# A change to a kernel

A Trainium2 kernel in raw Bass. Each change is traced through the code before it is run; then its result is given, and at the end why.

## The inputs

From the reference program:

~~~python
D_MODEL = 1024
BATCH = 1
SEQ = 256
DEPTH = 2
GRID_W = 64
HEAD_DIM = 64
ATTN_HEADS = 8
ATTN_KV_HEADS = 2
ATTN_WIDTH = ATTN_HEADS * HEAD_DIM
KV_WIDTH = ATTN_KV_HEADS * HEAD_DIM
HY_HEADS = 4
HY_WIDTH = HY_HEADS * HEAD_DIM
HY_ORDER = 2
FN_GROUPS = 4
FN_WIDTH = FN_GROUPS * HEAD_DIM
D_MIX = ATTN_WIDTH + HY_WIDTH + FN_WIDTH
HY_PROJ = (HY_ORDER + 1) * HY_WIDTH
IN_COLS = ATTN_WIDTH + 2 * KV_WIDTH + HY_PROJ + FN_WIDTH
Q_BLOCK = 128
ROPE_THETA = 10000.0
SHORT_CONV = 3
HY_BANDS = 8
HY_POS_FEATS = 1 + 2 * HY_BANDS
HY_FILTER_WIDTH = 64
HY_FILTERS = HY_ORDER * 2 * HY_WIDTH
HY_FAST_DECAY_PCT = 0.3
HY_SLOW_DECAY_PCT = 1.5
HY_DECAY_TARGET = 1e-2
PEER_KEYS = 128
PEER_EXPERTS = PEER_KEYS * PEER_KEYS
PEER_HEADS = 8
PEER_DK = 256
PEER_TOPK = 16
PEER_TOKEN_BLOCK = 128
EPS = 1e-6
kernel_name = 'hybrid_attn_hyena_fnet_peer_encoder'
_drawn_inputs = setup_inputs
def setup_inputs(seed: int = 0) -> dict:
    key = jax.random.key(seed)
    ks = jax.random.split(key, 32)
    def nrm(k, shape, scale):
        return jax.random.normal(k, shape, jnp.float32) * scale
    def gain(k, shape):
        return 1.0 + 0.02 * jax.random.normal(k, shape, jnp.float32)
    return {
        'x': nrm(ks[0], (BATCH, SEQ, D_MODEL), 1.0),
        'norm1_g': gain(ks[1], (DEPTH, D_MODEL)),
        'w_in': nrm(ks[2], (DEPTH, D_MODEL, IN_COLS), D_MODEL ** -0.5),
        'q_norm_g': gain(ks[3], (DEPTH, HEAD_DIM)),
        'k_norm_g': gain(ks[4], (DEPTH, HEAD_DIM)),
        'hy_conv_w': nrm(ks[5], (DEPTH, SHORT_CONV, HY_PROJ), SHORT_CONV ** -0.5),
        'hy_conv_b': nrm(ks[6], (DEPTH, HY_PROJ), 0.02),
        'hy_w1': nrm(ks[7], (DEPTH, HY_POS_FEATS, HY_FILTER_WIDTH), HY_POS_FEATS ** -0.5),
        'hy_b1': nrm(ks[8], (DEPTH, HY_FILTER_WIDTH), 0.02),
        'hy_freq1': gain(ks[9], (DEPTH, HY_FILTER_WIDTH)),
        'hy_w2': nrm(ks[10], (DEPTH, HY_FILTER_WIDTH, HY_FILTER_WIDTH), HY_FILTER_WIDTH ** -0.5),
        'hy_b2': nrm(ks[11], (DEPTH, HY_FILTER_WIDTH), 0.02),
        'hy_freq2': gain(ks[12], (DEPTH, HY_FILTER_WIDTH)),
        'hy_w3': nrm(ks[13], (DEPTH, HY_FILTER_WIDTH, HY_FILTERS), HY_FILTER_WIDTH ** -0.5),
        'hy_bias': nrm(ks[14], (DEPTH, HY_ORDER, HY_WIDTH), 0.1),
        'fn_w': nrm(ks[15], (DEPTH, FN_GROUPS, HEAD_DIM, HEAD_DIM), HEAD_DIM ** -0.5),
        'fn_b': nrm(ks[16], (DEPTH, FN_WIDTH), 0.02),
        'mix_norm_g': gain(ks[17], (DEPTH, D_MIX)),
        'w_out': nrm(ks[18], (DEPTH, D_MIX, D_MODEL), D_MIX ** -0.5),
        'norm2_g': gain(ks[19], (DEPTH, D_MODEL)),
        'peer_w_query': nrm(ks[20], (DEPTH, D_MODEL, PEER_HEADS * PEER_DK), D_MODEL ** -0.5),
        'peer_sub_keys': nrm(ks[21], (DEPTH, 2, PEER_HEADS, PEER_KEYS, PEER_DK // 2), (PEER_DK // 2) ** -0.5),
        'peer_u': nrm(ks[22], (DEPTH, PEER_EXPERTS, D_MODEL), D_MODEL ** -0.5),
        'peer_v': nrm(ks[23], (DEPTH, PEER_EXPERTS, D_MODEL), PEER_HEADS ** -0.5),
        'final_g': gain(ks[24], (D_MODEL,)),
    }
def setup_inputs(seed=0):
    import zlib
    import numpy as np
    out = dict(_drawn_inputs(seed))
    spreads = {}
    factors = {'hy_freq2': 2.676, 'final_g': 2.815}
    for name, (base, spread) in spreads.items():
        noise = np.random.default_rng([zlib.crc32(name.encode()), seed]).standard_normal(out[name].shape)
        drawn = base * np.exp(spread * noise) if base else spread * noise
        out[name] = __import__('jax').numpy.asarray(drawn.astype(out[name].dtype))
    for name, factor in factors.items():
        out[name] = (out[name] * factor).astype(out[name].dtype)
    return out
~~~

## The kernel

This version passes the check below. Parts that the changes do not touch are left out, as marked.

~~~python
from contextlib import ExitStack
import concourse.bass as bass
from concourse import mybir
ALU = mybir.AluOpType
ACT = mybir.ActivationFunctionType
AX = mybir.AxisListType
F32 = mybir.dt.float32
F32R = mybir.dt.float32r
BF16 = mybir.dt.bfloat16
U32 = mybir.dt.uint32
P = 128
DEPTH = 2
SEQ = 256
D = 1024
TB = SEQ // P
DT = D // P
HEAD = 64
HEADS, KV_HEADS = 8, 2
# ... lines 19 to 22 left out
PH, KEYS, TOPK = 8, 128, 16
# ... lines 24 to 35 left out
KC = {"ident": 0, "iota": 128, "ones": 256, "cos": 384, "sin": 512, "neg_half": 640, "not_first": 641, "iota16": 642}
# ... lines 37 to 51 left out
XN = 19712
# ... lines 53 to 60 left out
B0, A0, O0, Q0, U0, V0, TILES = 0, 8, 16, 24, 40, 168, 296
OUT_ORDER = (6, 7, 0, 1, 2, 3, 4, 5)
EARLY = 48
# ... lines 64 to 66 left out
LO_POOL = 2 * (O0 + 8) + 2 * EARLY + 2 * GROUPS
LO_DVE = 2 * TILES - LO_POOL
UNIT_BANKS = (4, 6, 4, 6)
FNET_BANKS, ATTN_BANKS, HYENA_BANKS = ((4, 5), (6, 7)), ((1, 2), (3, 0)), ((4, 5), (6, 7))
# ... lines 71 to 76 left out
        self.sem, self.per_layer = sem, per_layer
def at(signal, layer, count):
    return signal.sem, layer * signal.per_layer + count
def hybrid_encoder(nc, x_in, w_proj, sub_keys, tab_u, tab_v, pvec, pmat, gain_qk, kconst, cfilter,
                   cdft, final_g, out):
    with ExitStack() as ctx:
        def sb(name, shape, dt=F32):
            return ctx.enter_context(nc.sbuf_tensor(name, shape, dt))
        def sig(name, per_layer):
            return Signal(ctx.enter_context(nc.semaphore(name)), per_layer)
        work = sb("work", [P, P, SEQ])
        x = sb("x", [P, TB, D])
        x_hl = sb("x_hl", [P, DT, 2, SEQ], F32R)
        raw = sb("raw", [P, 4, D])
        tab_hi = sb("tab_hi", [P, 2, D], F32R)
        tab_lo = sb("tab_lo", [P, 2, D], F32R)
# ... lines 93 to 101 left out
        dist_abs = sb("dist_abs", [P, 4, P])
        sums = sb("sums", [P, 2, 2, SEQ])
        ps = ctx.enter_context(nc.psum_tensor("ps", [P, 8, 512], F32))
        x_hi, x_lo = x_hl[:, :, 0, :], x_hl[:, :, 1, :]
        workf = work[:, :, :].rearrange("p j t -> p (j t)")
        onef = onehot[:, :, :].rearrange("p s c -> p (s c)")
        w_halves = w_words[:, :, :].bitcast(BF16).rearrange("p t (k e) -> p t k e", e=2)
        rows = [onehot[:, s, 0:8 * P].rearrange("p (t k c) -> p t k c", t=4, k=2) for s in range(2)]
# ... lines 110 to 115 stand in the diff
            return workf[:, start:start + n]
        ident = kc[:, KC["ident"]:KC["ident"] + P]
        iota = kc[:, KC["iota"]:KC["iota"] + P]
        ones = kc[:, KC["ones"]:KC["ones"] + P]
        cos_r = kc[:, KC["cos"]:KC["cos"] + TB * HEAD].rearrange("p (b d) -> p b d", b=TB)
# ... lines 121 to 123 left out
        def par(name, i=0, rows=P):
            return pv[0:rows, PV[name] + i:PV[name] + i + 1]
        ss = small[:, 0:2]
        rinv = small[:, 2:4]
        ss4 = small[:, 60:64]
# ... lines 129 to 160 left out
        xn = area(XN, 2048).rearrange("p (b d) -> p b d", b=TB)
# ... lines 162 to 190 left out
        best = onef[:, 1536:1792].rearrange("p (b h n) -> p b h n", b=TB, h=PH)
# ... lines 192 to 209 left out
        hi_done = sig("hi_done", 2 * TILES)
        lo_pool = sig("lo_pool", LO_POOL)
        lo_dve = sig("lo_dve", LO_DVE)
        half_used = sig("half_used", 2 * TILES)
# ... lines 214 to 226 left out
        f_scaled = sig("f_scaled", 1)
        spec_ready = sig("spec_ready", 4)
        part_done = sig("part_done", 4)
        spec_done = sig("spec_done", 1)
        rope_tab_done = sig("rope_tab_done", 1)
# ... lines 232 to 241 stand in the diff
        qkv_done = sig("qkv_done", TB)
        qk_sq = sig("qk_sq", 4)
        conv_done = sig("conv_done", 3)
        fold_done = sig("fold_done", 2)
        zT_ready = sig("zT_ready", 2)
# ... lines 247 to 279 left out
        out_added = sig("out_added", 12)
# ... lines 281 to 286 left out
        gate_exp = sig("gate_exp", 1)
# ... lines 288 to 315 left out
        def half(buf, n, h, width=512):
            return buf[:, n % buf.shape[1], h * width:(h + 1) * width]
# ... lines 318 to 327 left out
        def _(sp):
# ... lines 329 to 372 left out
            for l in range(DEPTH):
# ... lines 374 to 395 left out
                for n in range(4):
                    slot_free(U0 + n)
                    sp.dma_start(raw[:, n, :], tab_u[l, n, :, :]).then_inc(raw_in[n].sem, 16)
                def load_tile(j, table, signal, offset, s=None):
                    slot = j % 4 if s is None else s
                    sp.wait_ge(*at(signal, l, j * 2 + offset - 6))
                    sp.dma_start(raw[:, slot, :], table[l, j, :, :]).then_inc(raw_in[slot].sem, 16)
# ... lines 403 to 428 left out
            sp.wait_ge(*at(whi_done, DEPTH - 1, (8192 + D) // SEQ))
            sp.wait_ge(*at(wlo_done, DEPTH - 1, (8192 + D) // SEQ))
            sp.dma_start(area(8192, D), final_g[:, :]).then_inc(fg_in.sem, 16)
            for b in range(TB):
                for h in range(2):
                    col = slice(h * 512, (h + 1) * 512)
                    sp.wait_ge(fin.sem, 2 * b + h + 1)
                    sp.dma_start(out[b * P:(b + 1) * P, col], xn[:, b, col]).then_inc(out_written.sem, 16)
# ... lines 437 to 445 left out
        def _(pe):
            mm, tr = nc.tensor.matmul, nc.tensor.transpose
            pe.wait_ge(const_in.sem, 16)
            for l in range(DEPTH):
# ... lines 450 to 452 left out
                def keep_clock(n, bank):
                    for _ in range(n):
                        mm(ps[:, bank, 0:P], ident, ident, start=True, stop=True)
# ... lines 456 to 463 left out
                def filter_taps(m, banks):
                    pe.wait_ge(*at(params_in, m, 16 * PARAM_PIECES))
                    pe.wait_ge(*at(sine_done, m, 2))
                    for n in range(2):
                        for b in range(TB):
                            rows = slice(64 * b, 64 * (b + 1))
                            last = mm(ps[:, banks[b] + n, :], f_h2[rows, b * P:(b + 1) * P],
# ... lines 471 to 473 left out
                def filter_norm(m, bank):
                    pe.wait_ge(*at(filt_total, m, 1))
                    for n in range(4):
                        last = mm(ps[:, bank, n:n + 1], f_total[:, n * P:(n + 1) * P], ones[:, 0:1], start=True, stop=True)
                    last.then_inc(f_norm_ready.sem, 1)
                def filter_spectrum(n, bank):
                    m, src = ((hcos, f_sum), (hsin, f_dif))[n // 2]
                    mm(ps[:, bank, :], m[:, n % 2, :], src[:, n % 2, :, :], start=True, stop=True)\
                        .then_inc(spec_ready.sem, 1)
                def fnet_matrix(m, bank):
                    pe.wait_ge(*at(params_in, m, 16 * PARAM_PIECES))
                    for n, name in enumerate(("bc", "bs")):
                        last = mm(ps[:, bank, n * 256:(n + 1) * 256], fc[:, CF[name]:CF[name] + P],
                                  fm[:, PM["fw"]:PM["fw"] + 256], start=True, stop=True)
                    last.then_inc(fn_m_ready.sem, 1)
                def transpose_x(done, first):
                    for b in range(TB):
                        pe.wait_ge(*at(xn_done, l, done + b + 1))
                        for k in (0, 4, 1, 5, 2, 6, 3, 7):
                            last = tr(ps[:, first + k % 4, (k // 4) * 256 + b * P:(k // 4) * 256 + (b + 1) * P],
# ... lines 494 to 499 stand in the diff
                        for c in range(4 * h, 4 * h + 4):
                            if k == 0 and c in (2, 4):
                                pe.wait_ge(*at(part_done, l, 2 + c // 2))
                            if k == 0 and c == 6:
                                pe.wait_ge(*at(f_mean, l, 1))
                            bank = ps[:, c // 2, (c % 2) * 256:(c % 2) * 256 + 256]
                            col = slice((c % 4) * P, (c % 4 + 1) * P)
                            hi, lo = half(tab_hi, A0 + k, h)[:, col], half(tab_lo, A0 + k, h)[:, col]
                            mm(bank, hi, x_lo[:, k, :], start=(k == 0 and c % 2 == 0), stop=False,
                               skip_group_check=True)
                            mm(bank, hi, x_hi[:, k, :], start=False, stop=False, skip_group_check=True)
                            last = mm(bank, lo, x_hi[:, k, :], start=False, stop=(k == DT - 1), skip_group_check=True)
                        last.then_inc(half_used.sem, 1)
                def qkv(k):
                    pe.wait_ge(*at(h_hi, l, k + 1))
                    if k:
                        pe.wait_ge(*at(h_lo, l, k + 1))
                    for h in range(2):
                        in_halves(B0 + k, h)
                        hi, lo = half(tab_hi, B0 + k, h, 384), half(tab_lo, B0 + k, h, 384)
                        for b in range(TB):
                            tok = slice(b * P, (b + 1) * P)
                            bank = ps[:, 4 + 2 * b + h, 0:384]
                            mm(bank, x_hi[:, k, tok], lo, start=(k == 0), stop=False)
                            mm(bank, x_hi[:, k, tok], hi, start=False, stop=False)
                            if k == 0 and h == 0 and b == 0:
                                pe.wait_ge(*at(h_lo, l, 1))
                            last = mm(bank, x_lo[:, k, tok], hi, start=False, stop=(k == DT - 1))
                        last.then_inc(half_used.sem, 1)
                if l == 0:
# ... lines 530 to 541 left out
                    pe.wait_ge(*at(h_lo, l, DT))
# ... lines 543 to 566 left out
                pe.wait_ge(*at(h_lo, l, DT))
# ... lines 568 to 671 left out
                def output_tile(n, banks, before=None):
                    c, first, final = OUT_ORDER[n], n in (0, 2), n in (1, 5)
                    for h, b in ((h, b) for h in range(2) for b in range(TB)):
# ... lines 675 to 684 left out
                        if b == 1:
                            last.then_inc(half_used.sem, 1)
                def output_last():
                    for b in range(TB):
                        tok = slice(b * P, (b + 1) * P)
                        for n in (6, 7):
                            c = OUT_ORDER[n]
                            for h in range(2):
# ... lines 693 to 701 left out
                                if b == 1:
                                    last.then_inc(half_used.sem, 1)
# ... lines 704 to 741 left out
                for n in range(3, 6):
                    output_tile(n, ATTN_BANKS)
                pe.wait_ge(*at(out_added, l, 4))
                pe.wait_ge(*at(hyena_sq, l, 1))
                group_sums(4, 6, HYENA_SUMS)
# ... lines 747 to 757 stand in the diff
                    for h in range(2):
                        in_halves(Q0 + n, h)
                        for c in range(4):
                            tile = part * 8 + h * 4 + c
                            bank = ps[:, tile // 2, (tile % 2) * 256:(tile % 2) * 256 + 256]
                            col = slice(c * P, (c + 1) * P)
                            hi, lo = half(tab_hi, Q0 + n, h)[:, col], half(tab_lo, Q0 + n, h)[:, col]
                            mm(bank, hi, x_hi[:, k, :], start=(k == 0 and c % 2 == 0), stop=False,
                               skip_group_check=True)
                            mm(bank, lo, x_hi[:, k, :], start=False, stop=False, skip_group_check=True)
                            if n == 0 and h == 0 and c == 0:
                                pe.wait_ge(*at(h_lo, l, DT + 1))
                            last = mm(bank, hi, x_lo[:, k, :], start=False, stop=(k == DT - 1), skip_group_check=True)
                        last.then_inc(half_used.sem, 1)
                pe.wait_ge(*at(subk_in, l, 16))
                pe.wait_ge(*at(query_act, l, 4))
                for part, b in ((0, 0), (0, 1), (1, 0), (1, 1)):
# ... lines 775 to 778 left out
                    for c in range(8 * part, 8 * part + 8):
                        last = mm(ps[:, 4 * b + c // 4, (c % 4) * P:(c % 4 + 1) * P],
# ... lines 781 to 783 left out
                def u_tile(i, s, signal, offset):
                    j = i * 4 + s
                    for h in range(2):
                        pe.wait_ge(*at(signal, l, j * 2 + offset + h + 1))
                        for k in range(4):
                            col = slice(k * P, (k + 1) * P)
# ... lines 790 to 794 left out
                        last.then_inc(half_used.sem, 1)
# ... lines 796 to 800 left out
                def gates(i, s, first):
# ... lines 802 to 806 left out
                    for t in range(4):
                        gate = ps[:, 4 + s % 2, t * P:(t + 1) * P]
                        for n, (word, end) in enumerate(PARTS):
                            last = mm(gate, columns[s % 2][:, t, :], row_halves[s % 2][:, t, word, :, end],
                                      start=(n == 0), stop=(n == 2))
                    last.then_inc(gates_ready.sem, 1)
                def u_gates(i, first=False):
                    for s in range(4):
# ... lines 815 to 817 left out
                        u_tile(i, s, lo_pool, LO_G)
                        if s % 2:
                            gates(i, s - 1, first)
                            gates(i, s, first)
                def u_tail(i):
                    for s in range(4):
# ... lines 824 to 829 stand in the diff
                u_product(EARLY // 4, False, lo_dve, LO_U)
                pe.wait_ge(*at(topk_done, l, 1))
                for n in range(3):
                    for b in range(TB):
                        last = tr(ps[:, 4 + n // 2, (n % 2) * 256 + b * P:(n % 2) * 256 + (b + 1) * P],
                                  chosen[:, n, b, :], ident)
                last.then_inc(picksT_ready.sem, 1)
                u_product(EARLY // 4 + 1, False, lo_dve, LO_U)
                pe.wait_ge(*at(picksT_done, l, 1))
                u_gates(GATE0 // 4, first=True)
                with pe.Fori(GATE0 // 4 + 1, GATE1 // 4) as i:
                    u_gates(i)
                with pe.Fori(GATE1 // 4, 32) as i:
                    u_tail(i)
                def v_product(i, first, final):
                    for s in range(4):
# ... lines 846 to 851 left out
                        for h, b in order:
# ... lines 853 to 862 left out
                            if b == 1:
                                last.then_inc(half_used.sem, 1)
# ... lines 865 to 889 left out
        def _(act):
            fn = nc.scalar.activation
            act.wait_ge(table_kept.sem, 1)
            fn(small[:, 125:126], small[:, 124:125], ACT.Square)
            for l in range(DEPTH):
                def upper(n, h, width=512):
                    if n >= 2:
                        act.wait_ge(*at(half_used, l, 2 * n - 2 if n in (A0, A0 + 1) else 2 * n + h - 3))
                    if h == 0:
                        act.wait_ge(*at(raw_in[n % 4], l, 16 * (n // 4 + 1)))
                    fn(half(tab_hi, n, h, width), half(raw, n, h, width), ACT.Copy).then_inc(hi_done.sem, 1)
                def square_sums():
                    for b in range(TB):
                        act.wait_ge(*at(layer_done, l, b + 1))
                        fn(x_lo[:, b * 4:(b + 1) * 4, :], x[:, b, :].rearrange("p (k t) -> p k t", k=4), ACT.Square,
                           accum_out=ss[:, b:b + 1]).then_inc(sq_sum.sem, 1)
                def transposed_upper(gain, done, first):
                    for k in range(DT):
                        if k < 4:
                            act.wait_ge(*at(xT_ready, l, done // 2 + k + 1))
                        else:
# ... lines 911 to 916 stand in the diff
                    act.wait_ge(*at(spec_ready, l, n + 1))
                    fn(spec_part[:, n, :], ps[:, bank, :], ACT.Copy).then_inc(part_done.sem, 1)
                def first_upper(h):
                    act.wait_ge(*at(half_used, l, h - 3))
                    upper(0, h, 384)
# ... lines 922 to 935 left out
                def sine(m, n):
                    act.wait_ge(*at(sine_arg, m, n + 1))
                    rows = slice(0, (64, P)[n])
                    fn((f_h1, f_h2)[n][rows, :], arg[rows, :], ACT.Sin).then_inc(sine_done.sem, 1)
                def filter_squares(m, b):
                    act.wait_ge(*at(filt_done, m, b + 1))
                    fn(filt_sq[:, b, :, :, :], filt[:, b, :, :, :], ACT.Square).then_inc(filt_sq_done.sem, 1)
# ... lines 943 to 960 left out
                act.wait_ge(*at(half_used, l, 2 * (B0 + DT)))
                for h, b in ((1, 0), (1, 1), (0, 0), (0, 1)):
# ... lines 963 to 965 left out
                    fn(rope[:, start:start + cols], ps[:, 4 + 2 * b + h, 0:cols], ACT.Square).then_inc(qk_sq.sem, 1)
# ... lines 967 to 976 left out
                for b in range(TB):
                    for g in range(KV_HEADS):
                        start = b * 640 + A_W + g * HEAD
                        last = fn(k_twice[:, b, g, :, :], rope[:, start:start + HEAD].rearrange("p (a d) -> p a d", a=1)
                                  .broadcast_to([P, 2, HEAD]), ACT.Copy,
                                  scale=r20[:, 10 * b + HEADS + g:10 * b + HEADS + g + 1])
# ... lines 983 to 985 left out
                for g, dst in ((3, k_t), (0, q_t[:, 0:2, :]), (1, q_t[:, 2:4, :])):
                    act.wait_ge(*at(qkT_ready, l, (2, 3, 0, 1)[g]))
                    fn(dst, ps[:, 4 + g, :].rearrange("p (k t) -> p k t", k=2), ACT.Copy,
                       scale=1.0 if g == 3 else float(HEAD) ** 0.5).then_inc(qkT_done.sem, 1)
                upper(13, 0)
                upper(13, 1)
                def exponentials(u):
                    act.wait_ge(*at(max_done, l, u + 1))
                    for s in range(4):
                        head = 10 * (u // 2) + 2 * s + u % 2
                        last = fn(probs[u][:, s, :],
                                  ps[:, UNIT_BANKS[u] + s // 2, (s % 2) * 256:(s % 2) * 256 + 256], ACT.Exp,
                                  bias=nmx[:, 4 * u + s:4 * u + s + 1], scale=r20[:, head:head + 1],
                                  accum_out=rs[:, 4 * u + s:4 * u + s + 1])
# ... lines 1000 to 1007 left out
                act.wait_ge(*at(half_used, l, 2 * (A0 + DT)))
                def channels_taken(g):
                    if g == 3:
                        fn(fn_u, ps[:, 3, :].rearrange("p (k t) -> p k t", k=2), ACT.Copy).then_inc(chan_done.sem, 1)
                    else:
                        fn(p_t[:, 2 * g:2 * g + 2, 1:257], ps[:, g, :].rearrange("p (k t) -> p k t", k=2),
                           ACT.Copy).then_inc(chan_done.sem, 1)
                def z_transposed(o):
                    act.wait_ge(*at(zT_ready, l, o + 1))
                    fn(z_t, ps[:, 0, :].rearrange("p (b c) -> p b c", b=TB), ACT.Copy).then_inc(zT_done.sem, 1)
# ... lines 1018 to 1024 left out
                def probs_transposed(u):
                    act.wait_ge(*at(pT_ready, l, u + 1))
                    fn(probs_t[:, u, 0, :, :], ps[:, UNIT_BANKS[u], :].rearrange("p (s q) -> p s q", q=P),
                       ACT.Copy).then_inc(pT_act.sem, 1)
                def attention_out(b):
                    act.wait_ge(*at(attn_ready, l, 2 * b + 2))
                    fn(mixed_sq[:, 0:4, b * P:(b + 1) * P], ps[:, 3, :].rearrange("p (k q) -> p k q", k=4),
                       ACT.Square).then_inc(attn_sq.sem, 1)
                    for k in range(4):
                        last = fn(x_hi[:, k, b * P:(b + 1) * P], ps[:, 3, k * P:(k + 1) * P], ACT.Copy,
                                  scale=par("gm", k))
# ... lines 1036 to 1045 left out
                for b in range(TB):
                    act.wait_ge(*at(fn1_ready, l, b + 1))
                    fn(fn_p[:, b, :, :, :], ps[:, 3 - b, :].rearrange("p (q m c) -> p q m c", q=2, m=2),
                       ACT.Copy).then_inc(fn1_done.sem, 1)
# ... lines 1050 to 1057 left out
                for q in range(2):
                    last = fn(fn_u[:, q, :], ps[:, 4, q * 256:(q + 1) * 256], ACT.Identity, bias=par("fb", q))
                last.then_inc(fn2_done.sem, 1)
                act.wait_ge(*at(fn2_done, l, 1))
                for q in range(2):
                    last = fn(x_hi[:, 6 + q, :], fn_u[:, q, :], ACT.Copy, scale=par("gm", 6 + q))
                last.then_inc(mix_hi.sem, 1)
                fn(mixed_sq[:, 6:8, :], fn_u, ACT.Square).then_inc(fnet_sq.sem, 1)
# ... lines 1066 to 1071 left out
                fn(mixed_sq[:, 4:6, :], conv[:, 0:2, :], ACT.Square).then_inc(hyena_sq.sem, 1)
                for q in range(2):
                    last = fn(x_hi[:, 4 + q, :], conv[:, q, :], ACT.Copy, scale=par("gm", 4 + q))
                last.then_inc(mix_hi.sem, 1)
                output_upper(4)
                for n in range(5, 8):
# ... lines 1078 to 1091 stand in the diff
                for g in range(4):
                    fn(query_t[:, 2 * g:2 * g + 2, :], ps[:, g, :].rearrange("p (k t) -> p k t", k=2),
                       ACT.Copy).then_inc(query_act.sem, 1)
# ... lines 1095 to 1102 stand in the diff
                       ACT.Copy).then_inc(scores_act.sem, 1)
                def u_upper(i, s):
                    for h in range(2):
                        act.wait_ge(*at(half_used, l, i * 8 + 2 * (U0 + s) + h - 3))
                        if h == 0:
                            act.wait_ge(*at(raw_in[s], l, i * 16 + 16 * (U0 // 4 + 1)))
                        fn(half(tab_hi, s, h), half(raw, s, h), ACT.Copy).then_inc(hi_done.sem, 1)
                def keep_part(n, bank, first=False):
                    act.wait_ge(*at(half_used, l, n * 4 + 2 * U0 + 4))
                    if not first:
                        act.wait_ge(*at(gelu_done, l, n - 1))
                    fn(sums[:, bank // 2, :, :], ps[:, bank:bank + 2, 256:512], ACT.Copy).then_inc(part_kept.sem, 1)
                def gelu(n, bank):
                    act.wait_ge(*at(summed, l, n + 1))
                    fn(work[:, bass.ds(2 * n, 2), :], sums[:, bank // 2, :, :], ACT.Gelu).then_inc(gelu_done.sem, 1)
# ... lines 1118 to 1124 left out
                    keep_part(i * 2, 0)
                    gelu(i * 2 - 1, 2)
                u_upper(0, 2)
                u_upper(0, 3)
                keep_part(0, 0, True)
                u_quad(1, True)
# ... lines 1131 to 1138 stand in the diff
                def gelu_of_sums(n, bank):
                    act.wait_ge(*at(summed, l, n + 1))
                    fn(ps[:, bank:bank + 2, 0:256], sums[:, bank // 2, :, :], ACT.Gelu).then_inc(gelu_done.sem, 1)
                def distances(i, s, first):
                    q = i * 2 + s // 2 - GATE0 // 2
                    if not (first and s == 0):
                        act.wait_ge(*at(hot_i_act, l, q))
                    for t in range(4):
                        last = fn(dist_abs[:, t, :], iota, ACT.Abs,
                                  bias=minus_i[:, bass.ds(i * 16 + 4 * s + t - 4 * GATE0, 1)])
                    last.then_inc(abs_done.sem, 1)
                def one_hot_i(i, s, first):
# ... lines 1151 to 1153 left out
                    fn(columns[0], dist_abs[:, :, :], ACT.Relu, scale=-1.0, bias=1.0).then_inc(hot_i_act.sem, 1)
# ... lines 1155 to 1194 left out
                def weight_upper(i, s):
                    fn(w_hi[:, s % 2, :], work[:, i * 4 + s, :], ACT.Copy).then_inc(whi_done.sem, 1)
                def v_quad(i, first=False):
                    for s in range(4):
                        for h in range(2):
                            act.wait_ge(*at(half_used, l, i * 8 + 2 * (V0 + s) + h - 3))
# ... lines 1201 to 1204 left out
                            fn(half(tab_hi, s, h), half(raw, s, h), ACT.Copy).then_inc(hi_done.sem, 1)
# ... lines 1206 to 1229 left out
            for n in range(2 * TB):
                act.wait_ge(last_added.sem, n + 1)
                fn(x_lo[:, 2 * n:2 * n + 2, :], x[:, n // 2, (n % 2) * 512:(n % 2 + 1) * 512]
                   .rearrange("p (k t) -> p k t", k=2), ACT.Square, scale=D ** -0.5,
                   accum_out=ss20[:, n:n + 1]).then_inc(last_sq.sem, 1)
        @block.gpsimd
        def _(pool):
            tt = nc.gpsimd.tensor_tensor
            pool.wait_ge(const_in.sem, 16)
            for l in range(DEPTH):
                def inverse_root(n, dst, src, width):
                    pool.wait_ge(*at(mean_sq, l, n))
                    tt(dst, src, neg_half.broadcast_to([P, width]), ALU.pow).then_inc(inv_root.sem, 1)
                def lower(n, h, width=512):
                    if n >= 2:
                        pool.wait_ge(*at(half_used, l, 2 * n - 2 if n in (A0, A0 + 1) else 2 * n + h - 3))
                    pool.wait_ge(*at(hi_done, l, 2 * n + h + 1))
                    tt(half(tab_lo, n, h, width), half(raw, n, h, width), half(tab_hi, n, h, width).bitcast(F32),
                       ALU.subtract).then_inc(lo_pool.sem, 1)
# ... lines 1249 to 1253 left out
                if l:
                    pool.wait_ge(*at(xn_done, l, TB))
# ... lines 1256 to 1275 left out
                def filter_root(m):
                    pool.wait_ge(*at(f_mean, m, 1))
                    tt(f_r, f_ms, neg_half.broadcast_to([P, 4]), ALU.pow).then_inc(f_root_done.sem, 1)
                if l == 0:
                    pool.wait_ge(*at(sumdif_done, l, 4))
                for n in range(A0, A0 + DT):
# ... lines 1282 to 1289 left out
                for n in range(O0 + 2, Q0):
                    if n == O0 + 4:
                        inverse_root(3, r6[:, 0:2], ms6[:, 0:2], 2)
                    lower(n, 0)
                    lower(n, 1)
# ... lines 1295 to 1313 stand in the diff
                nc.gpsimd.memset(area(GATE0 * SEQ, UNIT_A - GATE0 * SEQ), 1.0).then_inc(unit_set.sem, 1)
                with pool.Fori(GATE0 // 4, GATE1 // 4) as i:
                    u_lower(i)
                if l + 1 < DEPTH:
                    pool.wait_ge(*at(gqk_in, l + 1, 16))
# ... lines 1319 to 1325 left out
            for b in range(TB):
                pool.wait_ge(last_mean.sem, b + 1)
                tt(rinv[:, b:b + 1], ms[:, b:b + 1], neg_half, ALU.pow).then_inc(last_root.sem, 1)
        @block.vector
        def _(dve):
# ... lines 1331 to 1338 left out
            for l in range(DEPTH):
# ... lines 1340 to 1343 left out
                def norm_scale():
                    dve.wait_ge(*at(sq_sum, l, 2))
                    v.tensor_scalar(ms, ss, 1.0 / D, EPS, ALU.mult, ALU.add).then_inc(mean_sq.sem, 1)
                    dve.wait_ge(*at(inv_root, l, 1))
                    for b in range(TB):
                        v.tensor_scalar(xn[:, b, :], x[:, b, :], rinv[:, b:b + 1], None, ALU.mult)\
                            .then_inc(xn_done.sem, 1)
                def transposed_lower(gain, done, bank, first=0, end=DT):
                    for k in range(first, end):
                        dve.wait_ge(*at(h_hi, l, done + k + 1))
                        v.scalar_tensor_tensor(x_lo[:, k, :], ps[:, bank + k % 4, (k // 4) * 256:(k // 4) * 256 + 256],
                                               par(gain, k), x_hi[:, k, :].bitcast(F32), ALU.mult, ALU.subtract)\
                            .then_inc(h_lo.sem, 1)
                def sine_taken(m, n, bank):
                    rows = (64, P)[n]
                    dve.wait_ge(*at(mlp_ready, m, n + 1))
                    v.tensor_scalar(arg[0:rows, :], ps[0:rows, bank, 0:256], par(("b1", "b2")[n], rows=rows),
                                    par(("f1", "f2")[n], rows=rows), ALU.add, ALU.mult).then_inc(mlp_taken.sem, 1)
# ... lines 1362 to 1385 left out
                def filter_total(m):
                    dve.wait_ge(*at(filt_sq_done, m, TB))
                    link(v.tensor_tensor(filt_sq[:, 0, :, :, :], filt_sq[:, 0, :, :, :], filt_sq[:, 1, :, :, :], ALU.add))
                    v.tensor_tensor(f_total.rearrange("p (o c) -> p o c", o=2), filt_sq[:, 0, :, 0, :],
                                    filt_sq[:, 0, :, 1, :], ALU.add).then_inc(filt_total.sem, 1)
                def filter_mean(m, bank):
                    dve.wait_ge(*at(f_norm_ready, m, 1))
                    v.tensor_scalar(f_ms, ps[:, bank, 0:4], EPS, None, ALU.add).then_inc(f_mean.sem, 1)
                def filter_scale(m):
# ... lines 1395 to 1399 left out
                    v.tensor_tensor(hb, hb, f_n, ALU.mult).then_inc(f_scaled.sem, 1)
# ... lines 1401 to 1453 left out
                def hyena_fold(o):
# ... lines 1455 to 1457 left out
                    v.tensor_tensor(folded[:, 1, :, :], ahead, back, ALU.subtract).then_inc(fold_done.sem, 1)
# ... lines 1459 to 1496 left out
                def softmax_scale(u):
# ... lines 1498 to 1500 left out
                    v.tensor_tensor(probs[u], probs[u],
                                    rrs[:, 4 * u:4 * u + 4].rearrange("p (s a) -> p s a", a=1)
                                    .broadcast_to([P, 4, 256]), ALU.mult).then_inc(probs_done.sem, 1)
# ... lines 1504 to 1516 left out
                def lower(n, h):
                    dve.wait_ge(*at(half_used, l, 2 * n + h - 3))
                    dve.wait_ge(*at(hi_done, l, 2 * n + h + 1))
                    v.tensor_tensor(half(tab_lo, n, h), half(raw, n, h), half(tab_hi, n, h).bitcast(F32),
                                    ALU.subtract).then_inc(lo_dve.sem, 1)
                def group_mean(n, g, width, bank):
                    dve.wait_ge(*at(group_ready, l, n))
                    v.tensor_scalar(ms6[:, 2 * g:2 * g + 2], ps[:, bank, 0:2], 1.0 / width, EPS, ALU.mult,
                                    ALU.add).then_inc(mean_sq.sem, 1)
                def add_group(n, g, banks, blocks=(0, 1), halves=(0, 1)):
                    if n < 2:
                        dve.wait_ge(*at(half_used, l, 2 * (O0 + (2, 6)[n])))
                    elif blocks[0] == 0:
                        dve.wait_ge(*at(out_first, l, 1))
                    dve.wait_ge(*at(inv_root, l, 2 + n))
                    if n:
                        dve.wait_ge(*at(out_added, l, 4 * n))
                    for b in blocks:
                        for h in halves:
                            if n == 2 and b == 1:
                                dve.wait_ge(*at(half_used, l, 2 * Q0 - 1 + h))
                            v.scalar_tensor_tensor(x[:, b, h * 512:(h + 1) * 512], ps[:, banks[b][h], :],
                                                   r6[:, 2 * g + b:2 * g + b + 1], x[:, b, h * 512:(h + 1) * 512],
                                                   ALU.mult, ALU.add).then_inc(out_added.sem, 1)
# ... lines 1541 to 1565 left out
                dve.wait_ge(*at(half_used, l, 2 * (B0 + DT)))
# ... lines 1567 to 1572 left out
                for b in range(TB):
                    v.tensor_reduce(ss20[:, 10 * b:10 * b + 10], rope3[:, b, :].rearrange("p (n d) -> p n d", d=HEAD),
                                    AX.X, ALU.add).then_inc(qk_mean.sem, 1)
# ... lines 1576 to 1598 left out
                mixed_lower(2, [(6 + q, slice(0, SEQ), fn_u[:, q, :]) for q in range(2)])
# ... lines 1600 to 1606 left out
                add_group(0, 2, FNET_BANKS)
                hyena_gate(1)
                mixed_lower(4, [(4 + q, slice(0, SEQ), conv[:, q, :]) for q in range(2)])
                add_group(1, 0, ATTN_BANKS)
                group_mean(3, 1, HY_W, HYENA_SUMS)
                def block_mean(b):
# ... lines 1613 to 1642 stand in the diff
                        dve.wait_ge(*at(scores_act, l, 4))
                    v.tensor_copy(scores[:, 0, 4 * g:4 * g + 4, :], ps[:, g, :].rearrange("p (k n) -> p k n", k=4))\
                        .then_inc(scores_dve.sem, 1)
                settled(dve)
                def sum_pair(n, bank):
                    dve.wait_ge(*at(part_kept, l, n + 1))
                    both = sums[:, bank // 2, :, :]
                    v.tensor_tensor(both, ps[:, bank:bank + 2, 0:256], both, ALU.add).then_inc(summed.sem, 1)
# ... lines 1651 to 1684 left out
                v.tensor_tensor(bests, bests, ssg.rearrange("p (n a) -> p n a", a=1).broadcast_to([P, 16, 16]),
                                ALU.subtract).then_inc(best_done.sem, 1)
# ... lines 1687 to 1704 left out
                dve.wait_ge(*at(gate_exp, l, 1))
# ... lines 1706 to 1710 left out
                def u_lower_half(i, s, h):
                    dve.wait_ge(*at(half_used, l, i * 8 + 2 * (U0 + s) + h - 3))
                    dve.wait_ge(*at(hi_done, l, i * 8 + 2 * (U0 + s) + h + 1))
                    v.tensor_tensor(half(tab_lo, s, h), half(raw, s, h), half(tab_hi, s, h).bitcast(F32),
                                    ALU.subtract).then_inc(lo_dve.sem, 1)
# ... lines 1716 to 1735 left out
                v.tensor_tensor(w_halves[:, :, 1, 1], rest, w_halves[:, :, 0, 0], ALU.subtract).then_inc(picksT_done.sem, 1)
# ... lines 1737 to 1756 left out
                def gate_pair(n, bank, groups):
# ... lines 1758 to 1760 left out
                    v.tensor_tensor(pair, ps[:, bank:bank + 2, 0:256], pair, ALU.mult).then_inc(gated.sem, 1)
# ... lines 1762 to 1803 left out
                def v_lower(i, s, h):
                    dve.wait_ge(*at(half_used, l, i * 8 + 2 * (V0 + s) + h - 3))
                    dve.wait_ge(*at(hi_done, l, i * 8 + 2 * (V0 + s) + h + 1))
                    v.tensor_tensor(half(tab_lo, s, h), half(raw, s, h), half(tab_hi, s, h).bitcast(F32),
                                    ALU.subtract).then_inc(lo_dve.sem, 1)
# ... lines 1809 to 1875 left out
            for b in range(TB):
                for h in range(2):
                    col = slice(h * 512, (h + 1) * 512)
# ... lines 1879 to 1885 left out
            def last_scale(b, h):
                col = slice(h * 512, (h + 1) * 512)
# ... lines 1888 to 1898 left out
def constants():
# ... lines 1900 to 1906 left out
    col = np.tile(np.arange(64), SEQ // 64).astype(f32)
# ... lines 1908 to 1997 left out
~~~

## The check

Each version is built for the chip and then run in the instruction-level simulator with its race detector on. The run must end, and the outputs must be finite and agree with the reference within bounds. A version can fail by a data race, a semaphore race, a deadlock, NaN or inf, wrong values, a read of memory that it has not written, or a refusal by the build. The simulator fills memory that was never written with NaN and refuses most reads of bytes that still belong to an earlier tile.

## Change 1, to the kernel above

~~~diff
--- before.py
+++ after.py
@@ -110,6 +110,9 @@
         row_halves = [onehot[:, s, 0:8 * P].bitcast(BF16).rearrange("p (t k c e) -> p t k c e", t=4, k=2, e=2)
                       for s in range(2)]
         columns = [onehot[:, s, 8 * P:10 * P].bitcast(BF16).rearrange("p (t c) -> p t c", t=4) for s in range(2)]
+        diag = dist_abs[:, 0:TB, :]
+        token_scale = sums[:, 0, 0, :]
+        scaled = [sums[:, 1, n, :] for n in range(2)]
         picksf = picks[:, :, :].rearrange("p n t -> p (n t)")
         chosenf = chosen[:, :, :, :].rearrange("p n b t -> p (n b t)")
         def area(start, n):
@@ -232,10 +235,17 @@
         sq_sum = sig("sq_sum", 6)
         mean_sq = sig("mean_sq", 6)
         inv_root = sig("inv_root", 6)
-        xn_done = sig("xn_done", 2 * TB)
+        xn_done = sig("xn_done", TB)
         xT_ready = sig("xT_ready", 8)
         h_hi = sig("h_hi", 16)
         h_lo = sig("h_lo", 16)
+        diag_ready = sig("diag_ready", TB)
+        scale_ready = sig("scale_ready", 1)
+        scale_taken = sig("scale_taken", 1)
+        row_sum = sig("row_sum", DT)
+        row_scaled = sig("row_scaled", DT)
+        scaled_hi = sig("scaled_hi", DT)
+        scaled_lo = sig("scaled_lo", DT)
         fn_m_ready = sig("fn_m_ready", 1)
         fn_m_done = sig("fn_m_done", 1)
         chan_done = sig("chan_done", 4)
@@ -494,6 +504,14 @@
                                       xn[:, b, k * P:(k + 1) * P], ident)
                             if b == 1 and k >= 4:
                                 last.then_inc(xT_ready.sem, 1)
+                def transpose_rows(k0):
+                    for b in range(TB):
+                        pe.wait_ge(*at(out_added, l, 12 if k0 else 10 + b))
+                        for k in range(k0, k0 + 4):
+                            last = tr(ps[:, 4 + k // 2, (k % 2) * 256 + b * P:(k % 2) * 256 + (b + 1) * P],
+                                      x[:, b, k * P:(k + 1) * P], ident)
+                            if b == 1 and k % 2:
+                                last.then_inc(xT_ready.sem, 1)
                 def channels(k):
                     for h in range(2):
                         in_halves(A0 + k, h)
@@ -747,11 +765,20 @@
                 pe.wait_ge(*at(mix_lo, l, 4))
                 output_last()
                 pe.wait_ge(*at(out_added, l, 8))
-                keep_clock(14, 1)
-                transpose_x(2, 4)
+                transpose_rows(0)
                 keep_clock(3, 1)
                 for n in range(16):
                     part, k = n // 8, n % 8
+                    if n == 1:
+                        transpose_rows(4)
+                    if n == 6:
+                        pe.wait_ge(*at(h_lo, l, 2 * DT))
+                        pe.wait_ge(*at(diag_ready, l, TB))
+                        for b in range(TB):
+                            last = mm(ps[:, 7, b * P:(b + 1) * P], ones, diag[:, b, :], start=True, stop=True)
+                        last.then_inc(scale_ready.sem, 1)
+                    if n == 8:
+                        pe.wait_ge(*at(scale_taken, l, 1))
                     pe.wait_ge(*at(h_hi, l, DT + k + 1))
                     if n:
                         pe.wait_ge(*at(h_lo, l, DT + (DT if part else k + 1)))
@@ -824,6 +851,7 @@
                         if s % 2 == 0:
                             pe.wait_ge(*at(gated, l, i * 2 + s // 2 - 1 - GATE0 // 2))
                         u_tile(i, s, lo_dve, LO_T)
+                pe.wait_ge(*at(scaled_lo, l, DT))
                 u_product(0, True, lo_pool, LO_E)
                 with pe.Fori(1, EARLY // 4) as i:
                     u_product(i, False, lo_pool, LO_E)
@@ -911,6 +939,14 @@
                             act.wait_ge(*at(h_lo, l, done + k - 3))
                         fn(x_hi[:, k, :], ps[:, first + k % 4, (k // 4) * 256:(k // 4) * 256 + 256], ACT.Copy,
                            scale=par(gain, k)).then_inc(h_hi.sem, 1)
+                def rows_upper(start, end):
+                    for k in range(start, end):
+                        act.wait_ge(*at(xT_ready, l, 4 + k // 2 + 1))
+                        fn(x_hi[:, k, :], ps[:, 4 + k // 2, (k % 2) * 256:(k % 2) * 256 + 256], ACT.Copy,
+                           scale=par("g2", k)).then_inc(h_hi.sem, 1)
+                def scaled_upper(k):
+                    act.wait_ge(*at(row_scaled, l, k + 1))
+                    fn(x_hi[:, k, :], scaled[k % 2], ACT.Copy).then_inc(scaled_hi.sem, 1)
                 def spectrum_part(n, bank):
                     act.wait_ge(*at(filt_sq_done, l, TB))
                     act.wait_ge(*at(sumdif_done, l, 4))
@@ -1078,14 +1114,18 @@
                     output_upper(n)
                 upper(Q0, 0)
                 upper(Q0, 1)
-                for n in range(2 * TB):
-                    act.wait_ge(*at(out_added, l, 8 + n + 1))
-                    col = slice((n % 2) * 512, (n % 2 + 1) * 512)
-                    fn(xn[:, n // 2, col], x[:, n // 2, col], ACT.Square, scale=D ** -0.5,
-                       accum_out=ss4[:, n:n + 1]).then_inc(sq_sum.sem, 1)
+                def block_squares(b):
+                    for n in range(2 * b, 2 * b + 2):
+                        act.wait_ge(*at(out_added, l, 8 + n + 1))
+                        col = slice((n % 2) * 512, (n % 2 + 1) * 512)
+                        fn(xn[:, n // 2, col], x[:, n // 2, col], ACT.Square, scale=D ** -0.5,
+                           accum_out=ss4[:, n:n + 1]).then_inc(sq_sum.sem, 1)
+                block_squares(0)
+                rows_upper(0, 2)
                 upper(Q0 + 1, 0)
                 upper(Q0 + 1, 1)
-                transposed_upper("g2", 8, 4)
+                rows_upper(2, DT)
+                block_squares(1)
                 for n in range(Q0 + 2, Q0 + 10):
                     upper(n, 0)
                     upper(n, 1)
@@ -1095,8 +1135,15 @@
                 for n in range(Q0 + 10, U0 + 1):
                     upper(n, 0)
                     upper(n, 1)
+                    if n == Q0 + 10:
+                        act.wait_ge(*at(scale_ready, l, 1))
+                        fn(token_scale, ps[:, 7, 0:256], ACT.Copy).then_inc(scale_taken.sem, 1)
+                    else:
+                        scaled_upper(n - Q0 - 11)
                 upper(U0 + 1, 0)
+                scaled_upper(DT - 2)
                 upper(U0 + 1, 1)
+                scaled_upper(DT - 1)
                 for g in range(4):
                     act.wait_ge(*at(scores_ready, l, (3, 4, 7, 8)[g]))
                     fn(scores[:, 1, 4 * g:4 * g + 4, :], ps[:, 4 + g, :].rearrange("p (k n) -> p k n", k=4),
@@ -1131,8 +1178,9 @@
                 with act.Fori(2, 9) as i:
                     u_quad(i)
                 act.wait_ge(*at(best_done, l, 1))
-                fn(best.rearrange("p b h n -> p (b h n)"), best.rearrange("p b h n -> p (b h n)"),
-                   ACT.Exp).then_inc(gate_exp.sem, 1)
+                for b in range(TB):
+                    last = fn(best[:, b, :, :], best[:, b, :, :], ACT.Exp, scale=rinv[:, b:b + 1])
+                last.then_inc(gate_exp.sem, 1)
                 u_quad(9)
                 with act.Fori(10, GATE0 // 4) as i:
                     u_quad(i)
@@ -1295,19 +1343,37 @@
                 inverse_root(4, r6[:, 2:4], ms6[:, 2:4], 2)
                 for b in range(TB):
                     inverse_root(5 + b, rinv[:, b:b + 1], ms[:, b:b + 1], 1)
-                def u_lower(i):
-                    for s in range(4):
+                def u_lower_half(i, s, h):
+                    pool.wait_ge(*at(half_used, l, i * 8 + 2 * (U0 + s) + h - 3))
+                    pool.wait_ge(*at(hi_done, l, i * 8 + 2 * (U0 + s) + h + 1))
+                    tt(half(tab_lo, s, h), half(raw, s, h), half(tab_hi, s, h).bitcast(F32),
+                       ALU.subtract).then_inc(lo_pool.sem, 1)
+                def u_lower(i, first=0):
+                    for s in range(first, 4):
                         for h in range(2):
-                            pool.wait_ge(*at(half_used, l, i * 8 + 2 * (U0 + s) + h - 3))
-                            pool.wait_ge(*at(hi_done, l, i * 8 + 2 * (U0 + s) + h + 1))
-                            tt(half(tab_lo, s, h), half(raw, s, h), half(tab_hi, s, h).bitcast(F32),
-                               ALU.subtract).then_inc(lo_pool.sem, 1)
+                            u_lower_half(i, s, h)
                 def set_ones(start, end):
                     tt(area(start, P), ones, ones, ALU.mult)
                     return nc.gpsimd.memset(area(start + P, end - start - P), 1.0)
+                def scale_rows(k):
+                    pool.wait_ge(*at(half_used, l, 2 * (Q0 + 8 + k) + 2))
+                    if k >= 2:
+                        pool.wait_ge(*at(scaled_lo, l, k - 1))
+                    tt(scaled[k % 2], x_hi[:, k, :].bitcast(F32), x_lo[:, k, :].bitcast(F32), ALU.add)\
+                        .then_inc(row_sum.sem, 1)
+                    pool.wait_ge(*at(row_sum, l, k + 1))
+                    tt(scaled[k % 2], scaled[k % 2], token_scale, ALU.mult).then_inc(row_scaled.sem, 1)
                 pool.wait_ge(*at(xT_ready, l, 8))
                 set_ones(UNIT_A, CAND).then_inc(unit_set.sem, 1)
-                with pool.Fori(0, EARLY // 4) as i:
+                pool.wait_ge(*at(scale_taken, l, 1))
+                for k in range(DT - 2):
+                    scale_rows(k)
+                u_lower_half(0, 0, 0)
+                scale_rows(DT - 2)
+                u_lower_half(0, 0, 1)
+                scale_rows(DT - 1)
+                u_lower(0, 1)
+                with pool.Fori(1, EARLY // 4) as i:
                     u_lower(i)
                 pool.wait_ge(*at(topk_done, l, 1))
                 set_ones(CAND, P * SEQ).then_inc(unit_set.sem, 1)
@@ -1613,30 +1679,45 @@
                     dve.wait_ge(*at(sq_sum, l, 2 + 2 * b + 2))
                     v.scalar_tensor_tensor(ms[:, b:b + 1], ss4[:, 2 * b:2 * b + 1], EPS, ss4[:, 2 * b + 1:2 * b + 2],
                                            ALU.add, ALU.add).then_inc(mean_sq.sem, 1)
-                def block_scale(b):
-                    dve.wait_ge(*at(out_added, l, 8 + 2 * b + 2))
+                def rows_lower(start, end):
+                    for k in range(start, end):
+                        dve.wait_ge(*at(h_hi, l, DT + k + 1))
+                        v.scalar_tensor_tensor(x_lo[:, k, :], ps[:, 4 + k // 2, (k % 2) * 256:(k % 2) * 256 + 256],
+                                               par("g2", k), x_hi[:, k, :].bitcast(F32), ALU.mult, ALU.subtract)\
+                            .then_inc(h_lo.sem, 1)
+                def scale_diagonal(b):
                     dve.wait_ge(*at(inv_root, l, 5 + b))
-                    v.tensor_scalar(xn[:, b, :], x[:, b, :], rinv[:, b:b + 1], None, ALU.mult).then_inc(xn_done.sem, 1)
+                    v.tensor_scalar(diag[:, b, :], ident, rinv[:, b:b + 1], None, ALU.mult).then_inc(diag_ready.sem, 1)
+                def scaled_lower(k):
+                    dve.wait_ge(*at(scaled_hi, l, k + 1))
+                    v.tensor_tensor(x_lo[:, k, :], scaled[k % 2], x_hi[:, k, :].bitcast(F32), ALU.subtract)\
+                        .then_inc(scaled_lo.sem, 1)
                 add_group(2, 1, HYENA_BANKS, (0,))
                 lower(Q0, 0)
                 lower(Q0, 1)
-                add_group(2, 1, HYENA_BANKS, (1,), (0,))
-                block_mean(0)
-                add_group(2, 1, HYENA_BANKS, (1,), (1,))
-                block_scale(0)
-                block_mean(1)
-                block_scale(1)
-                transposed_lower("g2", 8, 4, 0, 2)
+                add_group(2, 1, HYENA_BANKS, (1,))
+                rows_lower(0, 2)
                 lower(Q0 + 1, 0)
                 lower(Q0 + 1, 1)
-                transposed_lower("g2", 8, 4, 2, DT)
+                rows_lower(2, DT)
                 for n in range(Q0 + 2, U0):
                     lower(n, 0)
                     lower(n, 1)
+                    if n == Q0 + 3:
+                        block_mean(0)
+                        block_mean(1)
+                    if n == Q0 + 4:
+                        scale_diagonal(0)
+                        scale_diagonal(1)
+                    if n >= Q0 + 11:
+                        scaled_lower(n - Q0 - 11)
+                scaled_lower(DT - 3)
                 dve.wait_ge(*at(half_used, l, 2 * U0))
                 for g in range(4):
                     v.tensor_copy(query_t[:, 8 + 2 * g:10 + 2 * g, :],
                                   ps[:, 4 + g, :].rearrange("p (k t) -> p k t", k=2)).then_inc(query_dve.sem, 1)
+                scaled_lower(DT - 2)
+                scaled_lower(DT - 1)
                 for g in range(4):
                     dve.wait_ge(*at(scores_ready, l, (1, 2, 5, 6)[g]))
                     if g == 3:
~~~

### Trace

1. Hunks in order.
 - Names: `diag` on `dist_abs[:, 0:2]`; `token_scale` on `sums[:, 0, 0]`; `scaled` on `sums[:, 1, 0/1]`.
 - Semaphores: `xn_done` drops to TB; seven are new.
 - PE: `transpose_rows` writes banks 4 to 7 from `x`. The query loop gains row transposes at n=1, a bank 7 product at n=6, and a wait on `scale_taken` at n=8. `scaled_lo` is awaited before `u_product(0)`.
 - ACT: `rows_upper`, `scaled_upper`, `block_squares`, the copy to `token_scale`, and an Exp with scale `rinv`.
 - Pool: `scale_rows` is mixed with the first U lowers.
 - DVE: `rows_lower`, `scale_diagonal`, `scaled_lower`; the block scaling is removed.

2. Does each changed semaphore still count right?
 - `xn_done`: `norm_scale` gives 2, and the waits stop at TB.
 - `xT_ready`: 4 from `transpose_x`, then one for k=1, 3, 5, 7, total 8. `rows_upper` waits for 4 + k//2 + 1, from 5 to 8.
 - `h_hi` and `h_lo`: 8 + 8 = 16.
 - `diag_ready` 2, `scale_taken` 1, and 8 each for the row signals.
 All agree with their per-layer sizes.

3. Does `transpose_rows(0)` read finished x and write free banks? `add_group(2)` takes banks 4,5 for out_added 9,10 and banks 6,7 for 11,12. Block 0 waits for 10. Block 1 waits for 11, which covers `x[:, 1, 0:512]`, the columns of k=0..3. The writes go to banks 4,5, both already read. `transpose_rows(4)` waits for 12 and writes banks 6,7. These closures hold.

4. The removed scaling had ordered the use of `xn`. Can `set_ones` meet `block_squares(1)`, which now writes `xn` after the transposes? On Pool, `inverse_root(6, ...)` comes earlier and waits for mean_sq 6. `block_mean(1)` supplies it after `sq_sum` 6, so both squares have finished. The order survives.

5. Is the deferred scaling the same arithmetic? Queries from g2·x give scores larger by 1/rinv per token. A positive factor leaves top-k alone, and `fn(best[:, b, :, :], ..., ACT.Exp, scale=rinv[:, b:b + 1])` restores the factor on differences. In the product of `ones` with the diagonal, each column t receives rinv[t] on every partition. `scale_rows` multiplies hi+lo by it before the U tiles. The formula holds.

6. Are the row buffers ordered? `scale_rows(0)` waits for half_used 2(Q0+8)+2, after PE's last read of row 0. At k=2 it waits for scaled_lo 1, so DVE has read `scaled[0]`, and ACT read it before that by `scaled_hi`. At k=7 it waits for scaled_lo 6, so row 5 has left `scaled[1]`. The in-place multiply waits for `row_sum` k+1. `scaled_lower(k)` follows `scaled_hi`, itself behind Pool's reads through `row_scaled`. `keep_part` may overwrite `sums` only after PE has used U0, behind scaled_lo 8. No conflict is found in these buffers.

7. May ACT and DVE share a bank in the row copies? Rows 0 and 1 are both in bank 4. `rows_upper` has no `h_lo` wait, so ACT's read for k=1 may run while DVE reads bank 4 for k=0, released by h_hi 9. The older `transposed_upper` waits with `h_lo, l, done + k - 3` before it returns to a bank. The Trainium skill's PSUM page counts two engines reading one bank and quadrant at the same time as a collision. This is a real exposure on the chip. It depends on overlap in time, and whether the check reports read against read is not shown.

8. Can PE reach n=6? n=0 needs h_hi 9 and h_lo 9, both from row 0. Then the n=1 transposes release rows 4 to 7. `block_squares(1)` needs out_added 12, available by then. DVE takes both means after `lower(Q0 + 3, ...)` and the diagonals after `lower(Q0 + 4, ...)`, which need only tiles up to Q0+2. At n=6, h_lo 16 and diag_ready 2 arrive. PE writes bank 7 and raises `scale_ready`. Tiles 6 and 7 then complete, leaving half_used at 2(Q0+8) = 64 with Q0=24.

9. Who lets PE start n=8? PE stops at `if n == 8: pe.wait_ge(*at(scale_taken, l, 1))`, ahead of both halves. Its only increment is ACT's `fn(token_scale, ps[:, 7, 0:256], ACT.Copy).then_inc(scale_taken.sem, 1)`.
 ACT's loop from Q0+10 places that copy after `upper(n, 0)` and `upper(n, 1)`. For n=34, `upper` waits for half_used 2n+h-3: 65 for h=0 and 66 for h=1.

10. Could half_used reach 65 before PE passes the wait? Tile 32 is Q0+8, the query loop's n=8. Its first half raises the count from 64 to 65, its second to 66. The earlier halves have all been counted, and each query half increments only once through `last.then_inc(half_used.sem, 1)`. The two-slot `tab_hi` confirms the meaning: tile 34 reuses the slot of tile 32. So `upper(34, 0)` needs PE to finish half 0 of n=8.
 The previous ACT loop ends at n=Q0+9=33, whose last wait is 66+1-3 = 64, which is met. The query copies between them cover banks 0 to 3, and the printed part raises no `half_used`.

11. The cycle is thus closed. PE holds at `scale_taken` 1 with half_used 64. ACT holds at half_used 65 before the instruction that would raise `scale_taken`. Pool waits on `scale_taken` too, and DVE holds at half_used 65. In layer 0 these are absolute values with no surplus from elsewhere, and no reordering moves ACT's copy ahead of its waiting predecessor.

12. Weighing: the bank 4 sharing comes earlier in time, but it depends on overlap and on how the check treats reads. The circular wait follows from the printed counts on every schedule. The forecast is a hang in layer 0 at the eighth query tile boundary.

Verdict before the run: it deadlocks (chance of passing: 3 in 100).

### Result

The version failed with a data race.

~~~text
PsumBankConflict: PSUM bank conflict (core 0): DVE READ(ps) and the earlier Activation READ(ps) both use PSUM bank 4, partitions 0-31, and nothing orders them: the earlier instruction is Activation instruction #141 and engine DVE is only synchronized with Activation instructions through #140.
Prior Instruction I-6302 : ACT Activation wait:S[xT_ready]>=5 out=[dt.float32r@x_hl_set+512:[[4096, 128], [1, 256]]] in=[dt.float32@ps_set+2304:[[4096, 128], [1, 256]], 0, dt.float32@pv_set+9:[[58, 128], [1, 1]], 0] func=ActivationFunctionType.Copy  update:S[h_hi]++1
Current Instruction I-9421 : DVE TensorScalarPtr wait:S[h_hi]>=9 out=[dt.float32r@x_hl_set+256:[[4096, 128], [1, 256]]] in=[dt.float32@ps_set+2048:[[4096, 128], [1, 256]], dt.float32@pv_set+8:[[58, 128], [1, 1]], dt.float32@x_hl_set:[[4096, 128], [1, 256]]] op0=AluOpType.mult reverse0=False op1=AluOpType.subtract reverse1=False apply_transpose=False is_tensor_scalar_addr=False is_scalar_tensor_tensor=True is_tensor_tensor_scan=False negate_second_output=False  update:S[h_lo]++1
~~~

## Trying a fix

Step 7 found it: I-6302 is `rows_upper` at k=1, reading `ps_set+2304`; I-9421 is `rows_lower` at k=0, reading `ps_set+2048`, released by `h_hi` 9. Rows 2 to 7 repeat it. DVE needs the pair's second `h_hi`. Steps 9 to 11's hidden cycle needs mending too.

~~~diff
--- before.py
+++ after.py
@@ -1133,11 +1133,10 @@
                     fn(query_t[:, 2 * g:2 * g + 2, :], ps[:, g, :].rearrange("p (k t) -> p k t", k=2),
                        ACT.Copy).then_inc(query_act.sem, 1)
+                act.wait_ge(*at(scale_ready, l, 1))
+                fn(token_scale, ps[:, 7, 0:256], ACT.Copy).then_inc(scale_taken.sem, 1)
                 for n in range(Q0 + 10, U0 + 1):
                     upper(n, 0)
                     upper(n, 1)
-                    if n == Q0 + 10:
-                        act.wait_ge(*at(scale_ready, l, 1))
-                        fn(token_scale, ps[:, 7, 0:256], ACT.Copy).then_inc(scale_taken.sem, 1)
-                    else:
+                    if n > Q0 + 10:
                         scaled_upper(n - Q0 - 11)
                 upper(U0 + 1, 0)
@@ -1682,5 +1681,5 @@
                 def rows_lower(start, end):
                     for k in range(start, end):
-                        dve.wait_ge(*at(h_hi, l, DT + k + 1))
+                        dve.wait_ge(*at(h_hi, l, DT + 2 * (k // 2) + 2))
                         v.scalar_tensor_tensor(x_lo[:, k, :], ps[:, 4 + k // 2, (k % 2) * 256:(k % 2) * 256 + 256],
                                                par("g2", k), x_hi[:, k, :].bitcast(F32), ALU.mult, ALU.subtract)\
~~~

DVE now starts each bank's two rows only after ACT has read both; ACT needs no reply, so no cycle arises. The `token_scale` copy needs `scale_ready` from n=6, and half_used 64 is met without n=8, so PE passes `scale_taken` before ACT asks for 65. No count changes. Left-out lines could still hide another use of `sums` or `dist_abs`, or a later order that the removed scaling gave, but the printed waits close. Chance of passing: 77 in 100.

The patched version passed the check.

The run confirms that the patched version passes. It was not run on a chip. The new `h_hi` wait cures the bank fault, giving up DVE's start on a pair's first row before ACT copies the second. The shared bank forbids the two reads only while nothing orders them; a wait by ACT on the first row's `h_lo` would also have ordered them. "PE passes `scale_taken` before ACT asks for 65" is not enforced: ACT only raises it before asking. The moved copy was never tested alone.

## Why change 1 failed

The rule is that two engines may not use one PSUM bank in the same 32-partition quadrant with nothing ordering them, reads and disjoint columns included. It comes from the message, and the Trainium skill's PSUM page says the same: ScalarE and VectorE reads collided on 20 of 20 executes, mostly with wrong data. Before the change rows k and k+4 shared a bank, and `transposed_upper` waited for row k's lower before returning to it. A chip would be harmed whenever the reads overlap.

The trace in hindsight. Step 7 found the exact pair and the missing `h_lo` wait, then discounted it: "whether the check reports read against read is not shown". The PSUM page it cites counts reads against reads as collisions, and the stated check includes a race detector, which, as the message shows, asks for an order and not for an actual overlap. Step 12 repeats the error by ranking the pair below the hang as overlap-dependent. The pair also comes before query tile n=8, so it is met first.

The hang of steps 9 to 11 recounts correctly, but it was not run: the check stopped earlier. The patched version moves the `token_scale` copy ahead of `upper(34, 0)`, so that version's pass does not test the hang on its own.

To carry over. When a change re-packs PSUM tiles that ACT and DVE read in turn, list the bank of each consecutive tile and require an order, by a wait on either engine, between ACT's and DVE's reads of one bank in the same 32-partition quadrant, disjoint columns and read against read included. The same holds for writes by either engine and for a matmul's write beside them. Rank such an unordered pair by where it is first met, not by the chance of overlap.
